# A change to a kernel

A Trainium2 kernel in Tile for eight cores. Each change is traced through the code before it is run; then its result is given, and at the end why.

## The inputs

From the reference program:

~~~python
D_MODEL = 1024
BATCH = 1
SEQ = 1024
DEPTH = 1
CHUNK = 64
D_MIX = D_MODEL
M_HEADS = 4
M_WIDTH = D_MIX // 2
M_HEAD_DIM = M_WIDTH // M_HEADS
CONV_K = 4
A_HEAD_DIM = 64
A_WIDTH = D_MIX - M_WIDTH
A_HEADS = A_WIDTH // A_HEAD_DIM
A_KV_HEADS = 2
A_GROUPS = A_HEADS // A_KV_HEADS
WINDOW = 128
W_CHUNKS = WINDOW // CHUNK
REL_BUCKETS = 32
REL_MAX_DIST = 128
N_GROUPS = 4
EXPERTS_PER_GROUP = 4
N_EXPERTS = N_GROUPS * EXPERTS_PER_GROUP
TOP_K_INNER = 2
D_EXPERT = 512
RMS_EPS = 1e-6
PROJ_SIZES = (M_WIDTH, M_WIDTH, M_WIDTH, M_WIDTH, M_HEADS, M_HEADS,
              A_WIDTH, A_KV_HEADS * A_HEAD_DIM, A_KV_HEADS * A_HEAD_DIM)
PROJ_WIDTH = sum(PROJ_SIZES)
F_GATE_OFFSET = 4 * M_WIDTH + M_HEADS
kernel_name = "hymba_mlstm_swa_sink_hier_moe"
_drawn_inputs = setup_float32
def setup_float32(seed: int = 0) -> dict:
    key = jax.random.key(0)
    ks = jax.random.split(key, 20)
    f32 = jnp.float32
    nrm = lambda k, shape, sc: jax.random.normal(k, shape, f32) * sc
    b_in = nrm(ks[2], (DEPTH, PROJ_WIDTH), 0.02)
    b_in = b_in.at[:, F_GATE_OFFSET:F_GATE_OFFSET + M_HEADS].add(jnp.linspace(3.0, 6.0, M_HEADS))
    return {
        "x": nrm(ks[0], (BATCH, SEQ, D_MODEL), 1.0),
        "norm_mix": 1.0 + nrm(ks[1], (DEPTH, D_MODEL), 0.02),
        "w_in": nrm(ks[3], (DEPTH, D_MODEL, PROJ_WIDTH), D_MODEL ** -0.5),
        "b_in": b_in,
        "conv_qk": nrm(ks[4], (DEPTH, CONV_K, 2 * M_WIDTH), CONV_K ** -0.5),
        "mlstm_norm": 1.0 + nrm(ks[5], (DEPTH, M_WIDTH), 0.02),
        "sinks": nrm(ks[6], (DEPTH, A_HEADS), 0.5),
        "rel_bias": nrm(ks[7], (REL_BUCKETS, A_HEADS), 0.5),
        "w_out": nrm(ks[8], (DEPTH, D_MIX, D_MODEL), D_MIX ** -0.5),
        "norm_ffn": 1.0 + nrm(ks[9], (DEPTH, D_MODEL), 0.02),
        "w_grp": nrm(ks[10], (DEPTH, D_MODEL, N_GROUPS), D_MODEL ** -0.5),
        "b_grp": nrm(ks[11], (DEPTH, N_GROUPS), 0.01),
        "w_er": nrm(ks[12], (DEPTH, D_MODEL, N_EXPERTS), D_MODEL ** -0.5),
        "b_er": nrm(ks[13], (DEPTH, N_EXPERTS), 0.01),
        "w_gate": nrm(ks[14], (DEPTH, N_EXPERTS, D_MODEL, D_EXPERT), D_MODEL ** -0.5),
        "w_up": nrm(ks[15], (DEPTH, N_EXPERTS, D_MODEL, D_EXPERT), D_MODEL ** -0.5),
        "w_down": nrm(ks[16], (DEPTH, N_EXPERTS, D_EXPERT, D_MODEL), D_EXPERT ** -0.5),
        "norm_final": 1.0 + nrm(ks[17], (D_MODEL,), 0.02),
    }
def setup_float32(seed=0):
    import zlib
    import numpy as np
    out = dict(_drawn_inputs(seed))
    spreads = {}
    factors = {'mlstm_norm': 3.302,
     'sinks': 8.0,
     'b_grp': 15.47,
     'b_er': 20.486,
     'norm_final': 8.258,
     'norm_ffn': 3.346}
    for name, (base, spread) in spreads.items():
        noise = np.random.default_rng([zlib.crc32(name.encode()), seed]).standard_normal(out[name].shape)
        drawn = base * np.exp(spread * noise) if base else spread * noise
        out[name] = __import__('jax').numpy.asarray(drawn.astype(out[name].dtype))
    for name, factor in factors.items():
        out[name] = (out[name] * factor).astype(out[name].dtype)
    return out
def setup_inputs():
    return {k: jnp.asarray(v).astype(jnp.bfloat16) for k, v in setup_float32(0).items()}
~~~

## The kernel

This version passes the check below. Parts that the changes do not touch are left out, as marked.

~~~python
import numpy as np
import ml_dtypes
import concourse.bass as bass
from concourse import mybir
from concourse.replica_groups import PhysicalAddress, get_dma_mask_from_physical, logical_to_physical_core_id
from concourse.kernels.custom_comms.mesh import tile_mesh_allgather_device, tile_mesh_alltoall_device
BF = mybir.dt.bfloat16
F32 = mybir.dt.float32
F16 = mybir.dt.float16
U32 = mybir.dt.uint32
AF = mybir.ActivationFunctionType
ALU = mybir.AluOpType
AX = mybir.AxisListType
G = [list(range(8))]
EIGHT = ("core_a", "core_b", "hbm")
NEG = -1.0e30
NW = 3
KAPPA = 0.25 * 128.0 ** -0.5
def input_shard_spec():
    return {
        "rel_bias": (None, ("core_a", "core_b")),
        "sinks": (None, ("core_a", "core_b")),
    }
def _buckets():
    def small(n):
        if n < 8:
            return n
        for lim, b in ((12, 8), (16, 9), (23, 10), (32, 11), (46, 12), (64, 13), (91, 14)):
            if n < lim:
                return b
        return 15
    return [small(abs(i - 191)) + (16 if i > 191 else 0) for i in range(320)]
def _consts():
# ... lines 34 to 40 left out
    for i, k in enumerate(_buckets()):
        oh[k, i] = 1.0
    pt = np.zeros((8, 128, 2), np.float32)
    for p in range(8):
        pt[p, :, 0] = p % 2
        pt[p, :, 1] = 0.0 if p % 2 else NEG
    bf = ml_dtypes.bfloat16
    return b.astype(bf), oh.astype(bf), pt
def kernel(tc, ins, outs):
    nc = tc.nc
    V, S, T, PL, SY = nc.vector, nc.scalar, nc.tensor, nc.gpsimd, nc.sync
# ... lines 52 to 55 left out
    bias_d = nc.dram_tensor("bias_scr", [128, 2, 320], BF)
# ... lines 57 to 61 left out
    with tc.sbuf_pool(name="sb", bufs=1) as sb, tc.sbuf_pool(name="wk", bufs=2) as wk:
        from contextlib import ExitStack
        es_p = ExitStack()
        pp = es_p.enter_context(tc.psum_pool(name="ps", bufs=8))
        psp = [pp]
        es_a = ExitStack()
        es_b = ExitStack()
        PERS = {"iou", "rbf", "onesq", "cbs", "rows", "cfs", "xown", "nffb", "nfin", "wo", "wg0", "wg1", "wu0", "wu1", "wd0", "wd1", "onesf",
                "onesb", "epst", "cols", "rb", "wr", "wrf", "wr2", "mra", "mrm"}
        es_1 = ExitStack()
        P1 = {"xa0", "xa1", "xa2", "xa3", "xh", "wqk", "wgv", "wat", "wog", "dg", "Rb", "bb", "xT", "wgvh", "wgvl", "wath", "wogh", "wogl", "wogp", "wqp"} | {f"wqk{a}{c}" for a in "hl" for c in range(2)}
        cur = [es_a.enter_context(tc.sbuf_pool(name="pa", bufs=1))]
        pa1 = es_1.enter_context(tc.sbuf_pool(name="pa1", bufs=1))
        def mk(name, shape, dt=F32):
            return (sb if name in PERS else pa1 if name in P1 else cur[0]).tile(shape, dt, name=name, tag=name)
        def ps(shape=(128, 512), dt=F32):
            return psp[0].tile(list(shape), dt, name="psb", tag="psb")
        S.preload_act_table_set("natural_log_exp_and_others")
        cb = mk("cbs", [128, 352], BF)
        SY.dma_start(out=cb[:], in_=cb_d[:, :])
        identb, ut = cb[:, 0:128], cb[:, 128:256]
        rowa = mk("rowa", [8, 128], BF)
        SY.dma_start(out=rowa[:], in_=ins["norm_mix"][0].rearrange("(a b) -> a b", b=128))
        xt_ = []
        for j in range(4):
            t = mk(f"xa{j}", [128, 1024], BF)
            SY.dma_start(out=t[:], in_=x_d[bass.ds(half * 512 + 128 * j, 128), :])
            xt_.append(t)
        w_d = ins["w_in"][0].rearrange("(k p) c -> p k c", p=128)
        wqk = mk("wqk", [128, 8, 256], BF)
# ... lines 92 to 96 left out
        rows = mk("rows", [32, 128], BF)
# ... lines 98 to 103 left out
        def wload(dst, c0, n):
            SY.dma_start(out=dst, in_=w_d[:, :, bass.ds(c0, n)])
        def bload(dst, c0, n):
            SY.dma_start(out=dst, in_=ins["b_in"][:, bass.ds(c0, n)].to_broadcast([128, n]))
# ... lines 108 to 113 left out
        bload(bb[:, 8:136], head * 128 + 1024, 128)
        SY.dma_start(out=rows[0:8, :], in_=ins["norm_ffn"][0].rearrange("(a b) -> a b", b=128))
        SY.dma_start(out=rows[8:12, :], in_=ins["mlstm_norm"][0].rearrange("(a b) -> a b", b=128))
        SY.dma_start(out=rows[12:14, :], in_=ins["b_in"][0, 0:1024].rearrange("(a b) -> a b", b=512)[:, bass.ds(head * 128, 128)])
        SY.dma_start(out=rows[14:18, :], in_=ins["conv_qk"][0, :, bass.ds(head * 128, 128)])
        SY.dma_start(out=rows[18:22, :], in_=ins["conv_qk"][0, :, bass.ds(head * 128 + 512, 128)])
        wload(wat[:, :, 0:128], head * 128 + 2056, 128)
        wload(wat[:, :, 128:192], kvh * 64 + 2568, 64)
# ... lines 122 to 126 left out
        bload(bb[:, 200:328], head * 128 + 1536, 128)
        SY.dma_start(out=bb[:, 328:456], in_=ins["mlstm_norm"][:, bass.ds(head * 128, 128)].to_broadcast([128, 128]))
        SY.dma_start(out=oh[:], in_=oh_d[:, :])
        SY.dma_start(out=relb[:], in_=ins["rel_bias"][:, :])
        SY.dma_start(out=flag[:], in_=pt_d[bass.ds(pid, 1), :, :].rearrange("a p c -> (a p) c"))
        SY.dma_start(out=sink[:], in_=ins["sinks"][:, :].to_broadcast([128, 2]))
        xown = mk("xown", [128, 1024], BF)
        wr = mk("wr", [128, 8, 20], BF)
        rb = mk("rb", [128, 20], BF)
        nffb = mk("nffb", [128, 1024], BF)
        nfin = mk("nfin", [128, 1024], BF)
        es_m = ExitStack()
        es_m.enter_context(tc.manual_schedule(engines={mybir.EngineType.SP, mybir.EngineType.PE, mybir.EngineType.Activation, mybir.EngineType.DVE}))
        onesf = mk("onesf", [128, 128], F32)
        V.memset(onesf[:], 1.0)
        onesq = mk("onesq", [128, 128], BF)
        PL.memset(onesq[:], 1.0)
        onesb = mk("onesb", [1, 128], BF)
        V.memset(onesb[:], 1.0)
        epst = mk("epst", [128, 2], F32)
        V.memset(epst[:, 0:1], 1e-6)
        V.memset(epst[:, 1:2], 1.0)
        eps, one = epst[:, 0:1], epst[:, 1:2]
        fum = mk("fum", [65, 512], F32)
        PL.memset(fum[:], 0.0)
# ... lines 152 to 156 left out
        PL.memset(one5[:], 1.0)
        cf = mk("cfs", [128, 224], F32)
        PL.tensor_copy(cf[:, 0:128], cb[:, 0:128])
        PL.tensor_copy(cf[:, 128:224], cb[:, 256:352])
        identf, iota64, iota16, grp16 = cf[:, 0:128], cf[:, 128:192], cf[:, 192:208], cf[:, 208:224]
        iou = mk("iou", [128, 32], U32)
        PL.tensor_copy(iou[:], cb[:, 320:352])
        wrf = mk("wrf", [128, 8, 24], F32)
        PL.memset(wrf[:], 0.0)
        rbf = mk("rbf", [128, 24], F32)
# ... lines 167 to 170 left out
        def warm(n):
            for _ in range(n):
                T.matmul(wmp[:, 0:128], identb, identb, start=True, stop=True)
# ... lines 174 to 180 left out
        def xtrans(t):
            p = ps([128, 8, 128], BF)
            for k in range(8):
                T.transpose(p[:, k, :], xs[t][:, k * 128:(k + 1) * 128], identb)
            xp[t] = p
            if t:
                (S.copy if t % 2 else V.tensor_copy)(xT[:, :, t * 128:(t + 1) * 128], p[:])
        def xcopy0():
            V.tensor_copy(xT[:, :, 0:128], xp[0][:])
# ... lines 190 to 205 left out
        def stat(t):
            j = wk.tile([128, 1024], BF, name="junk")
            S.activation(j[:], xs[t][:], AF.Square, accum_out=ss[:, t:t + 1])
# ... lines 209 to 213 left out
        def qk_mm(c, k):
            for i, w in enumerate((wqkh[c], wqkl[c])):
                T.matmul(pqk[c][:], w[:, k, :], xT[:, k, 128:640], start=(k == 0 and i == 0), stop=(k == 7 and i == 1))
        def k_hi(k):
            V.tensor_scalar(wqkh[1][:, k, :], wqk[:, k, 128:256], nm_c[:, k:k + 1], None, ALU.mult)
# ... lines 219 to 230 left out
        j = wk.tile([128, 1024], BF, name="junk")
# ... lines 232 to 248 left out
        def halo(c):
            for k in range(8):
                for i, w in enumerate((wqkh[c], wqkl[c])):
                    T.matmul(ph[c][:], w[:, k, :], xT[:, k, 64:128], start=(k == 0 and i == 0), stop=(k == 7 and i == 1))
# ... lines 253 to 266 left out
        cols = mk("cols", [128, 32], F32)
# ... lines 268 to 278 left out
        def cw(c, j):
            return cols[:, 22 + 4 * c + j:23 + 4 * c + j]
        def pre_in(c):
            V.tensor_mul(pre[c][:, 3:515], pqk[c][:], Rb[:, 128:640])
            V.tensor_mul(pre[c][:, 0:3], ph[c][:, 61:64], Rb[:, 125:128])
            V.tensor_scalar(pre[c][:, 0:3], pre[c][:, 0:3], cols[:, 20 + c:21 + c], flag[:, 0:1], ALU.add, ALU.mult)
            V.tensor_scalar(pre[c][:, 0:3], pre[c][:, 0:3], cols[:, 20 + c:21 + c], None, ALU.subtract)
        def conv_tap0(c):
            S.activation(cvs[c][:], pre[c][:, 0:512], AF.Identity, scale=cw(c, 0), bias=csum[:, c:c + 1])
        def conv_step(c, j):
            V.scalar_tensor_tensor(cvs[c][:], pre[c][:, j:j + 512], cw(c, j), cvs[c][:], ALU.mult, ALU.add)
# ... lines 290 to 293 left out
        for t in range(4):
            T.matmul(pg_[0:33, t * 128:(t + 1) * 128], gl[:, t, :], identf, start=True, stop=True)
        for k in range(4, 8):
            qk_mm(0, k)
        halo(0)
        SY.dma_start(out=rb[:, 0:4], in_=ins["b_grp"][:, :].to_broadcast([128, 4]))
        SY.dma_start(out=rb[:, 4:20], in_=ins["b_er"][:, :].to_broadcast([128, 16]))
        SY.dma_start(out=wr[:, :, 0:4], in_=ins["w_grp"][0].rearrange("(k p) c -> p k c", p=128))
        SY.dma_start(out=wr[:, :, 4:20], in_=ins["w_er"][0].rearrange("(k p) c -> p k c", p=128))
        wown = pa1.tile([128, 1024], BF, name="wown", tag="xa0")
        SY.dma_start(out=wown[:], in_=ins["w_out"][0, bass.ds(pid * 128, 128), :])
        wo = mk("wo", [128, 8, 1024], BF)
        wo_d = ins["w_out"][0].rearrange("(k p) c -> p k c", p=128)
        for j in range(4):
            SY.dma_start(out=wo[:, 2 * j:2 * j + 2, :], in_=wo_d[:, 2 * j:2 * j + 2, :])
        SY.dma_start(out=xown[:], in_=x_d.rearrange("(a s) d -> s a d", s=8)[bass.ds(pid, 1), :, :].rearrange("s a d -> (s a) d"))
        SY.dma_start(out=nffb[:], in_=ins["norm_ffn"][:, :].to_broadcast([128, 1024]))
        wath = mk("wath", [128, 8, 256], F16)
        PL.tensor_tensor(wath[:], wat[:], nmb.to_broadcast([128, 8, 256]), ALU.mult)
        relt = mk("relt", [32, 2, 128], BF)
        PL.tensor_copy(relt[:], relb[:].rearrange("p (h o) -> p h o", o=1).to_broadcast([32, 2, 128]))
        wogp = pa1.tile([128, 8, 128], F32, name="wogp", tag="wqp")
        wogh, wogl = mk("wogh", [128, 8, 128], BF), mk("wogl", [128, 8, 128], BF)
        PL.tensor_tensor(wogp[:], wog[:], nmb.to_broadcast([128, 8, 128]), ALU.mult)
        S.copy(wogh[:], wogp[:])
        PL.tensor_sub(wogl[:], wogp[:], wogh[:])
        nfb = nf_c.rearrange("p (a c) -> p a c", c=1)
        PL.tensor_tensor(wrf[:, :, 0:4], wr[:, :, 0:4], nfb.to_broadcast([128, 8, 4]), ALU.mult)
        PL.tensor_tensor(wrf[:, :, 8:24], wr[:, :, 4:20], nfb.to_broadcast([128, 8, 16]), ALU.mult)
        wr2 = mk("wr2", [128, 8, 2, 24], BF)
        PL.tensor_copy(wr2[:, :, 0, :], wrf[:])
        PL.tensor_sub(wr2[:, :, 1, :], wrf[:], wr2[:, :, 0, :])
        PL.tensor_copy(rbf[:, 0:4], rb[:, 0:4])
        PL.tensor_copy(rbf[:, 8:24], rb[:, 4:20])
        for j in range(1, 4):
            conv_step(1, j)
# ... lines 330 to 341 left out
        BW = SY.dma_start(out=bias_d[:, :, :], in_=bsk[:])
        bias = mk("bias", [128, 2, 192], BF)
        SY.dma_start(out=bias[:], in_=bass.AP(bias_d, 127, [[639, 128], [320, 2], [1, 192]]))
        wg, wu, wd = [], [], []
        def load_expert(e, after=None):
            for nm, lst, shp, src in (("wg", wg, [128, 8, 512], "w_gate"), ("wu", wu, [128, 8, 512], "w_up"), ("wd", wd, [128, 4, 1024], "w_down")):
                t = mk(f"{nm}{e}", shp, BF)
                d = SY.dma_start(out=t[:], in_=ins[src][0, bass.ds(pid * 2 + e, 1)].rearrange("a (k p) f -> p (a k) f", p=128))
                if after is not None:
                    tc.add_manual_dep(d.ins, after.ins.name, mybir.DependencyInfo(mybir.DependencyClass.Sync, mybir.DependencyReason.DATA), reason="late weights")
                lst.append(t)
            return d
# ... lines 354 to 361 left out
        def zt(t):
            return za[2][:, 0, :] if t == 0 else za[(t - 1) // 2][:, (t - 1) % 2, :]
        def att_proj(ts):
            p = ps([128, 2, 256])
            c0 = 128 if ts[0] == 0 else 0
            n = len(ts)
            for m, t in enumerate(ts):
                for k in range(8):
                    T.matmul(p[:, m, c0:256], xT[:, k, t * 128:(t + 1) * 128], wath[:, k, c0:256], start=(k == 0 and m == 0), stop=(k == 7 and m == n - 1))
            return p
        def att_out(p, ts):
            for m, t in enumerate(ts):
                c0 = 128 if t == 0 else 0
                S.activation(zt(t)[:, c0:192], p[:, m, c0:192], AF.Copy, scale=rstd[:, t:t + 1])
            for m, t in enumerate(ts):
                V.scalar_tensor_tensor(zv[t][:], p[:, m, 192:256], rstd[:, t:t + 1], bb[:, 136:200], ALU.mult, ALU.add)
# ... lines 378 to 404 left out
        woT = pa1.tile([128, 8, 128], BF, name="woT", tag="xa1")
# ... lines 406 to 418 left out
        call = mk("call", [128, 8, 154], F32)
        tile_mesh_allgather_device(tc, call[:], cx[:], "R p f -> S p R f", replica_groups=G)
        att_out(a34, (3, 4))
        att_out(a0, (0,))
# ... lines 423 to 425 left out
        PL.tensor_copy(bias0[:, :, 64:192], bias[:, :, 64:192])
        PL.tensor_scalar(bias0[:, :, 0:64], bias[:, :, 0:64], flag[:, 1:2], None, ALU.add)
        sinkf = mk("sinkf", [128, 4, 2], F32)
        for i in range(4):
            PL.tensor_copy(sinkf[:, i, :], sink[:])
        ww2 = sb.tile([128, 8, 2, 24], BF, name="ww2", tag="wrf")
        PL.tensor_copy(ww2[:, :, 0, :], call[:, :, 130:154])
        PL.tensor_sub(ww2[:, :, 1, :], call[:, :, 130:154], ww2[:, :, 0, :])
        pq = pp.tile([64, 2, 512], F16, name="psq", tag="psb")
# ... lines 435 to 439 left out
            S.activation(aqT[:, h, :], pq[:, h, :], AF.Identity, bias=bcol[:, h:h + 1])
        pkk = pp.tile([64, 640], F16, name="pskk", tag="psb")
        for t in range(5):
            T.transpose(pkk[:, t * 128:(t + 1) * 128], zt(t)[:, 128:192], id16[:])
        akT = mk("akT", [64, 640], F16)
        V.tensor_scalar(akT[:], pkk[:], bcol[:, 2:3], None, ALU.add)
        S.activation(pre[0][:, 0:512], cvs[0][:], AF.Tanh, scale=0.5)
        V.scalar_tensor_tensor(qk[0][:], pre[0][:, 0:512], 1.0, cvs[0][:], ALU.add, ALU.mult)
        Mb = ps()
        T.matmul(Mb[:], onesf[64:65, :], Mr, start=True, stop=True)
        po_ = ps([128, 4, 128])
        def o_proj(t):
            sl = slice(128 + t * 128, 256 + t * 128)
            for k in range(8):
                for i, w in enumerate((wogh, wogl)):
                    T.matmul(po_[:, t, :], xT[:, k, sl], w[:, k, :], start=(k == 0 and i == 0 and t == 0), stop=(k == 7 and i == 1 and t == 3))
        o_proj(0)
        mx = mk("mx", [128, 4, 2], F32)
# ... lines 458 to 463 left out
        PT = mk("PTa", [128, 8, 256], F16)
        psc = {}
        def score_mm(i):
            psc[i] = ps([128, 2, 192])
            T.matmul(psc[i][:], identb, (bias0 if i == 0 else bias)[:], start=True, stop=False)
            for h in range(2):
                T.matmul(psc[i][:, h, :], aqT[:, h, i * 128:(i + 1) * 128], akT[:, 64 + 128 * i:256 + 128 * i], start=False, stop=(h == 1))
        def row_max(b):
            r = slice(4 * b, 4 * b + 4)
            mxb = mx[:, 2 * b:2 * b + 2, :].rearrange("p a b -> p (a b)")
            skb = sinkf[:, 2 * b:2 * b + 2, :].rearrange("p a b -> p (a b)")
            for i in (2 * b, 2 * b + 1):
                V.tensor_reduce(mx[:, i, :], psc[i][:], AX.X, ALU.max)
            V.scalar_tensor_tensor(mxb, mxb, 0.125, skb, ALU.mult, ALU.max)
            V.tensor_scalar(nmx[:, r], mxb, -1.0, None, ALU.mult)
            V.tensor_add(es[:, r], skb, nmx[:, r])
        def soft_exp(b):
            for g in range(4 * b, 4 * b + 4):
                S.activation(Pm[:, g, 64:256], psc[g // 2][:, g % 2, :], AF.Exp, scale=0.125, bias=nmx[:, g:g + 1], accum_out=sm[:, g:g + 1])
        D = []
# ... lines 484 to 496 left out
        def w_mm(b):
            w = 512 - 128 * b
            p = ps()
            T.matmul(p[:, 0:w], kT[:, b * 128:(b + 1) * 128], qT[:, b * 128:512], start=True, stop=True)
            t = mk(f"W{b}", [128, w], F32)
            V.tensor_mul(t[:], p[:, 0:w], D[b][:])
            Wt.append(t)
# ... lines 504 to 509 left out
        to = cvs[1][:].rearrange("p (a c) -> p a c", a=4)
        nd1 = cur[0].tile([128, 4, 129], F32, name="nd1", tag="pre0")
        nd = cur[0].tile([128, 4, 129], F32, name="nd", tag="pre1")
# ... lines 513 to 523 left out
        def intra(j):
            o = pn[j // 2][:, (j % 2) * 129:(j % 2) * 129 + 129]
            for b in range(j + 1):
                T.matmul(o, Wt[b][:, (j - b) * 128:(j - b + 1) * 128], vaug[:, b, 8:137], start=(b == 0), stop=(b == j))
        def pt_mm(i):
            p = pp.tile([128, 2, 256], F16, name="pspt", tag="psb")
            for h in range(2):
                for u in range(2):
                    T.transpose(p[:, h, u * 128:(u + 1) * 128], Pm[:, 2 * i + h, u * 128:(u + 1) * 128], id16[:])
            (S.copy if i % 2 else V.tensor_copy)(PT[:, 2 * i:2 * i + 2, :], p[:])
# ... lines 534 to 540 left out
        def nd1_out(j):
            S.activation(nd1[:, j, :], pn[j // 2][:, (j % 2) * 129:(j % 2) * 129 + 129], AF.Copy, scale=ab[:, 0, j:j + 1])
# ... lines 543 to 547 left out
        S.activation(to, to, AF.Tanh, scale=0.5)
# ... lines 549 to 554 left out
        for j in range(4):
            V.scalar_tensor_tensor(nd[:, j, :], pin[j // 2][:, j % 2, :], ab[:, 1, j:j + 1], nd1[:, j, :], ALU.mult, ALU.add)
            jk = wk.tile([128, 128], F32, name="jk")
# ... lines 558 to 567 left out
        mixa = cur[0].tile([128, 4, 128], F32, name="mixa", tag="cv0")
# ... lines 569 to 572 left out
        for i in range(4):
            for h in range(2):
                T.matmul(po[:, 2 * i + h, :], PT[:, 2 * i + h, 0:128], zv[i][:], start=True, stop=False)
                T.matmul(po[:, 2 * i + h, :], PT[:, 2 * i + h, 128:256], zv[i + 1][:], start=False, stop=True)
        es_1.close()
        cur[0] = es_a.enter_context(tc.sbuf_pool(name="pa2", bufs=1, reuse_waits="tile"))
        mixm = mk("mixm", [128, 4, 128], F32)
        V.tensor_tensor(mixm[:], to, hs[:].rearrange("p (a o) -> p a o", o=1).to_broadcast([128, 4, 128]), ALU.mult)
        mrm = mk("mrm", [64, 8, 128], F32)
        tile_mesh_alltoall_device(tc, mrm[:], mixm[:], "R (q S) i f -> S (i q) R f", replica_groups=G, stream="mixm")
        mixw = V.tensor_tensor(mixa[:].rearrange("p i (h d) -> p i h d", h=2),
                        po[:].rearrange("p (i h) d -> p i h d", h=2),
                        rs[:].rearrange("p (i h o) -> p i h o", h=2, o=1).to_broadcast([128, 4, 2, 64]), ALU.mult)
        mra = mk("mra", [64, 8, 128], F32)
        tile_mesh_alltoall_device(tc, mra[:], mixa[:], "R (q S) i f -> S (i q) R f", replica_groups=G, stream="mixa")
        load_expert(1, mixw)
        SY.dma_start(out=nfin[:], in_=ins["norm_final"].rearrange("(a d) -> a d", a=1).to_broadcast([128, 1024]))
        es_a.close()
        cur[0] = es_b.enter_context(tc.sbuf_pool(name="pb", bufs=1, reuse_waits="tile"))
        wk2 = es_b.enter_context(tc.sbuf_pool(name="wk2", bufs=2, reuse_waits="tile"))
        es_p.close()
        psp[0] = es_b.enter_context(tc.psum_pool(name="ps6", bufs=6, reuse_waits="tile"))
        pacc = es_b.enter_context(tc.psum_pool(name="ps2", bufs=2, reuse_waits="tile"))
        po3 = [pacc.tile([128, 512], F32, name="po3", tag="po3") for hf in range(2)]
        H = (slice(0, 512), slice(512, 1024))
        pl = ps()
        pxo = ps([128, 8, 128], BF)
        for k in range(8):
            T.transpose(pxo[:, k, :], xown[:, k * 128:(k + 1) * 128], identb)
        for hf in range(2):
            T.matmul(po3[hf][:], identb, xown[:, H[hf]], start=True, stop=False)
        xoT = mk("xoT", [128, 8, 128], BF)
        S.copy(xoT[:], pxo[:])
        def mix_in(part, mr):
            mTh = mk(f"mTh{part}", [128, 4, 128], BF)
            mTl = mk(f"mTl{part}", [128, 4, 128], BF)
            p = ps([128, 4, 128])
            for h in range(4):
                for hf in range(2):
                    T.transpose(p[:, h, hf * 64:(hf + 1) * 64], mr[:, 2 * h + hf, :], identf[0:64, 0:64])
            S.copy(mTh[:], p[:])
            V.tensor_sub(mTl[:], p[:], mTh[:])
            return mTh, mTl
        def mix_mm(part, mTh):
            for hf in range(2):
                for k in range(4):
                    T.matmul(po3[hf][:], mTh[:, k, :], wo[:, 4 * part + k, H[hf]], start=False, stop=(part == 1 and k == 3))
        def mix_logits(part, mT):
            for i, mt in enumerate(mT):
                for k in range(4):
                    T.matmul(pl[:, 0:48], mt[:, k, :], ww2[:, 4 * part + k].rearrange("p a c -> p (a c)"), start=False, stop=(part == 1 and i == 1 and k == 3))
        for k in range(8):
            T.matmul(pl[:, 0:48], xoT[:, k, :], wr2[:, k].rearrange("p a c -> p (a c)"), start=(k == 0), stop=False)
        mT0 = mix_in(0, mrm)
        mix_mm(0, mT0[0])
        mT1 = mix_in(1, mra)
        mix_logits(0, mT0)
        mix_mm(1, mT1[0])
        mix_logits(1, mT1)
        wm2 = ps()
        def warm2(n):
            for _ in range(n):
                T.matmul(wm2[:, 0:128], identb, identb, start=True, stop=True)
        warm2(36)
        s2 = mk("s2", [128, 4], F32)
        x1 = mk("x1", [128, 1024], F32)
        hw = mk("hw", [128, 1024], F32)
        j = wk2.tile([128, 512], F32, name="junkf", bufs=1)
        S.activation(j[:], po3[0][:], AF.Square, accum_out=s2[:, 0:1])
        V.tensor_copy(x1[:, H[0]], po3[0][:])
        V.tensor_scalar(s2[:, 0:1], s2[:, 0:1], 1.0 / 1024, 1e-6, ALU.mult, ALU.add)
        PL.tensor_mul(hw[:, H[0]], x1[:, H[0]], nffb[:, H[0]])
        S.activation(j[:], po3[1][:], AF.Square, accum_out=s2[:, 1:2])
        S.activation(s2[:, 2:3], s2[:, 1:2], AF.Ln, bias=s2[:, 0:1], scale=1.0 / 1024)
        S.activation(s2[:, 2:3], s2[:, 2:3], AF.Exp, scale=-0.5)
        S.copy(x1[:, H[1]], po3[1][:])
        r2 = s2[:, 2:3]
        PL.tensor_mul(hw[:, H[1]], x1[:, H[1]], nffb[:, H[1]])
        hn2 = mk("hn2", [128, 1024], BF)
        S.activation(hn2[:, H[0]], hw[:, H[0]], AF.Copy, scale=r2)
# ... lines 653 to 667 left out
        A = mk("A", [128, 2, 16], BF)
# ... lines 669 to 677 left out
        NS = 16 * NW
        rke = rk[:].rearrange("p (s e o) -> p e s o", e=2, o=1)
        Pk = [mk(f"Pk{e}", [128, 8, 32], BF) for e in range(2)]
        Pk2 = mk("Pk2", [128, 2, 8, 16], BF)
        def place(out, e, c0, n):
            V.tensor_tensor(out, rke[:, e].to_broadcast([128, 8, n]),
                            iota64[:, c0 + 1:c0 + n + 1].rearrange("p (o c) -> p o c", o=1).to_broadcast([128, 8, n]), ALU.is_equal)
        place(Pk[0][:], 0, 0, 32)
        place(Pk[1][:], 1, 0, 32)
        def pk(e, w):
            return Pk[e][:, :, w * 16:(w + 1) * 16] if w < 2 else Pk2[:, e]
        pn = ps()
        for i in range(2):
            T.matmul(pn[:, 0:16], onesq[:], A[:, i, :], start=(i == 0), stop=(i == 1))
        cnt = mk("cnt", [16, 16], F32)
        S.copy(cnt[:], pn[0:16, 0:16])
        cntr = mk("cntr", [16, 8, 2], F32)
        tile_mesh_alltoall_device(tc, cntr[:], cnt[:].rearrange("p (s e) -> p s e", e=2), replica_groups=G, stream="cnt")
        rcv = []
        for e in range(3):
            shp = [128, 8, 8, 32] if e < 2 else [128, 8, 8, 2, 16]
            snd = mk(f"snd{e}", shp, BF)
            if e == 2:
                place(Pk2[:, 0], 0, 32, 16)
                place(Pk2[:, 1], 1, 32, 16)
            for k in range(8):
                p = ps()
                T.matmul(p[:, 0:256], hn2[:, k * 128:(k + 1) * 128], (Pk[e][:].rearrange("p s c -> p (s c)") if e < 2 else Pk2[:].rearrange("p e s c -> p (e s c)")), start=True, stop=True)
                cp = S.copy if k % 2 else V.tensor_copy
                if e < 2:
                    cp(snd[:, :, k, :], p[:, 0:256].rearrange("p (s c) -> p s c", s=8))
                else:
                    cp(snd[:, :, k].rearrange("p s e c -> p e s c"), p[:, 0:256].rearrange("p (e s c) -> p e s c", e=2, s=8))
            r = mk(f"rcv{e}", shp, BF)
            pat = "p r k c -> p r (k c)" if e < 2 else "p r k e c -> p r (k e c)"
            tile_mesh_alltoall_device(tc, r[:].rearrange(pat), snd[:].rearrange(pat), replica_groups=G, stream=f"x{e}")
            rcv.append(r)
        def tok(e, k, w0):
            return rcv[e][:, :, k, :] if w0 == 0 else rcv[2][:, :, k, e, :]
        pg = mk("pg", [128, 4], F32)
        V.tensor_scalar(pg[:, 3:4], g8[:, 0:1], -1.0, None, ALU.mult)
        ge = mk("ge", [128, 4], F32)
        S.activation(ge[:], lg[:, 0:4], AF.Exp, bias=pg[:, 3:4], accum_out=pg[:, 0:1])
        w2 = mk("w2", [128, 4], F32)
        V.tensor_sub(w2[:, 0:1], e8[:, 1:2], e8[:, 0:1])
        S.activation(w2[:, 1:2], w2[:, 0:1], AF.Exp)
        Pg = mk("Pg", [128, 2, NW, 8, 16], BF)
        V.tensor_scalar(w2[:, 2:3], w2[:, 1:2], 1.0, None, ALU.add)
        V.tensor_mul(w2[:, 2:3], w2[:, 2:3], pg[:, 0:1])
        V.reciprocal(w2[:, 2:3], w2[:, 2:3])
        V.tensor_mul(w2[:, 3:4], w2[:, 2:3], w2[:, 1:2])
        gw = mk("gw", [128, 16], F32)
        V.tensor_scalar(gw[:], A[:, 0, :], w2[:, 2:3], None, ALU.mult)
        V.scalar_tensor_tensor(gw[:], A[:, 1, :], w2[:, 3:4], gw[:], ALU.mult, ALU.add)
        gwe = gw[:].rearrange("p (s e o) -> p e s o", e=2, o=1)
        for e in range(2):
            for w in range(NW):
                V.tensor_tensor(Pg[:, e, w], pk(e, w), gwe[:, e].to_broadcast([128, 8, 16]), ALU.mult)
        cmx = mk("cmx", [16, 2], F32)
        V.tensor_reduce(cmx[:], cntr[:].rearrange("p r e -> p e r"), AX.X, ALU.max)
        cmi = mk("cmi", [16, 4], U32)
        V.tensor_copy(cmi[:, 0:2], cmx[:])
        V.tensor_reduce(cmx[0:1, 0:1], cnt[0:1, :], AX.X, ALU.max)
        V.tensor_copy(cmi[0:1, 2:3], cmx[0:1, 0:1])
        ENG3 = (mybir.EngineType.PE, mybir.EngineType.Activation, mybir.EngineType.DVE)
        YN = ((NW,), (2, NW - 2))
        ysb = [[mk(f"ysb{e}{a}", [128, n, 1024], BF) for a, n in enumerate(YN[e])] for e in range(2)]
        yrc = [[mk(f"yrc{e}{a}", [128, n, 1024], BF) for a, n in enumerate(YN[e])] for e in range(2)]
        PL.memset(ysb[0][0][:, 2:NW, :], 0.0)
        PL.memset(ysb[1][1][:], 0.0)
        def yslot(y, e, w):
            return y[0][0][:, w, :] if e == 0 else y[1][w // 2][:, w % 2, :]
        def ffn(e, w0, nw):
            n = nw * 128
            hT = wk2.tile([128, 4, nw, 8, 16], BF, name=f"hT{nw}")
            for f in range(4):
                pgt, pup = ps([128, 8, nw * 16]), ps([128, 8, nw * 16])
                for pt, wt in ((pgt, wg[e]), (pup, wu[e])):
                    for k in range(8):
                        T.matmul(pt[:], wt[:, k, f * 128:(f + 1) * 128], tok(e, k, w0), start=(k == 0), stop=(k == 7))
                sg = wk2.tile([128, 8, nw * 16], F32, name=f"sg{nw}")
                S.activation(sg[:], pgt[:], AF.Silu)
                V.tensor_mul(hT[:, f].rearrange("p w r c -> p r w c"), sg[:].rearrange("p r (w c) -> p r w c", c=16),
                             pup[:].rearrange("p r (w c) -> p r w c", c=16))
            pd = [[ps() for hf in range(2)] for w in range(nw)]
            for f in range(4):
                for w in range(nw):
                    for hf in range(2):
                        T.matmul(pd[w][hf][:], hT[:, f, w].rearrange("p r c -> p (r c)"), wd[e][:, f, hf * 512:(hf + 1) * 512], start=(f == 0), stop=(f == 3))
            for w in range(nw):
                for hf in range(2):
                    (S.copy if hf else V.tensor_copy)(yslot(ysb, e, w0 + w)[:, hf * 512:(hf + 1) * 512], pd[w][hf][:])
        def combine(e, w0, w1):
            for w in range(w0, w1):
                for hf in range(2):
                    T.matmul(po3[hf][:], PTm[:, e * NW + w, :], yslot(yrc, e, w)[:, H[hf]], start=False, stop=(e == 1 and w == NW - 1))
        def back(e, a):
            tile_mesh_alltoall_device(tc, yrc[e][a][:], ysb[e][a][:], "R (S c) g f -> S (R c) g f", replica_groups=G, stream=f"y{e}{a}")
        ffn(0, 0, 2)
        PTm = mk("PTm", [128, 2 * NW, 128], BF)
        for g in range(2 * NW):
            p = ps([128, 128], BF)
            T.transpose(p[:], Pg[:, g // NW, g % NW].rearrange("p s c -> p (s c)"), identb)
            (S.copy if g % 2 else V.tensor_copy)(PTm[:, g, :], p[:])
        need = [nc.values_load(cmi[0:1, e:e + 1], engines=ENG3, min_val=0, max_val=128) for e in range(1)]
        with tc.If(need[0] > 32):
            ffn(0, 2, 1)
        back(0, 0)
        ffn(1, 0, 2)
        back(1, 0)
        need.append(nc.values_load(cmi[0:1, 1:2], engines=ENG3, min_val=0, max_val=128))
        with tc.If(need[1] > 32):
            ffn(1, 2, 1)
        back(1, 1)
        for hf in range(2):
            T.matmul(po3[hf][:], identf, x1[:, H[hf]], start=True, stop=False)
        combine(0, 0, NW)
        ENG5 = ENG3 + (mybir.EngineType.SP, mybir.EngineType.Pool)
        over = nc.values_load(cmi[0:1, 2:3], engines=ENG5, min_val=0, max_val=128)
        with tc.If(over > NS):
            gov = mk("gov", [128, 16], F32)
            V.tensor_scalar(gov[:], rk[:], float(NS) + 0.5, None, ALU.is_ge)
            V.tensor_mul(gov[:], gov[:], gw[:])
            hn2T = cur[0].tile([128, 8, 128], BF, name="hn2T", tag="snd1")
            for k in range(8):
                p = ps([128, 128], BF)
                T.transpose(p[:], hn2[:, k * 128:(k + 1) * 128], identb)
                V.tensor_copy(hn2T[:, k, :], p[:])
            cni = mk("cni", [1, 16], U32)
            V.tensor_copy(cni[:], cnt[0:1, :])
            with tc.For_i(0, 16) as ex:
                mine = nc.values_load(cni[0:1, bass.ds(ex, 1)], engines=ENG5, min_val=0, max_val=128)
                with tc.If(mine > NS):
                    SY.dma_start(out=wg[0][:], in_=ins["w_gate"][0, bass.ds(ex, 1)].rearrange("a (k p) f -> p (a k) f", p=128))
                    SY.dma_start(out=wu[0][:], in_=ins["w_up"][0, bass.ds(ex, 1)].rearrange("a (k p) f -> p (a k) f", p=128))
                    SY.dma_start(out=wd[0][:], in_=ins["w_down"][0, bass.ds(ex, 1)].rearrange("a (k p) f -> p (a k) f", p=128))
                    hO = wk2.tile([128, 4, 128], BF, name="hO")
                    for f in range(4):
                        pgt, pup = ps(), ps()
                        for pt, wt in ((pgt, wg[0]), (pup, wu[0])):
                            for k in range(8):
                                T.matmul(pt[:, 0:128], wt[:, k, f * 128:(f + 1) * 128], hn2T[:, k, :], start=(k == 0), stop=(k == 7))
                        sg = wk2.tile([128, 8, 16], F32, name="sg1")
                        sgf = sg[:].rearrange("p r c -> p (r c)")
                        S.activation(sgf, pgt[:, 0:128], AF.Silu)
                        V.tensor_mul(hO[:, f, :], sgf, pup[:, 0:128])
                    yo = wk2.tile([128, 1024], F32, name="yo", bufs=1)
                    for hf in range(2):
                        p = ps()
                        for f in range(4):
                            T.matmul(p[:], hO[:, f, :], wd[0][:, f, H[hf]], start=(f == 0), stop=(f == 3))
                        V.tensor_scalar(yo[:, H[hf]], p[:], gov[:, bass.ds(ex, 1)], None, ALU.mult)
                        T.matmul(po3[hf][:], identf, yo[:, H[hf]], start=False, stop=False)
        S.preload_act_table_set("natural_log_exp_and_others")
        combine(1, 0, NW)
        s3 = mk("s3", [128, 4], F32)
        xf = cur[0].tile([128, 1024], F32, name="xf", tag="snd0")
        j = wk2.tile([128, 512], F32, name="jf", bufs=1)
        S.activation(j[:], po3[0][:], AF.Square, accum_out=s3[:, 0:1])
        V.tensor_scalar(s3[:, 2:3], s3[:, 0:1], 1.0 / 1024, 1e-6, ALU.mult, ALU.add)
        S.activation(j[:], po3[1][:], AF.Square, accum_out=s3[:, 1:2])
        for hf in range(2):
            V.tensor_mul(xf[:, H[hf]], po3[hf][:], nfin[:, H[hf]])
        S.activation(s3[:, 3:4], s3[:, 1:2], AF.Ln, bias=s3[:, 2:3], scale=1.0 / 1024)
        S.activation(s3[:, 3:4], s3[:, 3:4], AF.Exp, scale=-0.5)
        ob = mk("ob", [128, 1024], BF)
        S.activation(ob[:, H[0]], xf[:, H[0]], AF.Copy, scale=s3[:, 3:4])
        V.tensor_scalar(ob[:, H[1]], xf[:, H[1]], s3[:, 3:4], None, ALU.mult)
        oa = cur[0].tile([128, 7, 1024], BF, name="oall", tag="oall")
        with tc.collective(replica_groups=G, shared_outs=[oa[:, g, :] for g in range(7)], sems=7, stream="out") as cc:
            for arm in tc.SwitchCoreId([mybir.EngineType.Pool], n=256):
                me = int(arm.logical)
# ... lines 850 to 852 left out
                def mask(r):
                    return get_dma_mask_from_physical(logical_to_physical_core_id(base + r, arm.node_id_4), root)
                r = me - base
                if r:
                    cc.remote_dma(oa[:, r - 1, :], ob[:], remote_sem=cc.sems[r - 1], pid=dst.pnc, routing_id=dst.rid, dma_engine_mask=mask(r))
                else:
                    cc.wait_entry_barrier(synchronizes=[])
                    for g in range(7):
# ... lines 861 to 869 left out
~~~

## The check

Each version is built for the chip and then run in the instruction-level simulator with its race detector on. The run must end, and the outputs must be finite and agree with the reference within bounds. A version can fail by a data race, a semaphore race, a deadlock, NaN or inf, wrong values, a read of memory that it has not written, or a refusal by the build. The simulator fills memory that was never written with NaN and refuses most reads of bytes that still belong to an earlier tile. Tile gives a tile its slot at its first write; tiles of one tag take their slots in the order in which the code first writes them, while other ready work may be reordered; a deadlock over slots is found when the kernel is built. The race detector takes semaphore waits and drains, with what follows from them, as order. Queue order serves between TensorE's matmuls and transposes, except in the row-tile case below; on another engine it does not order a compute instruction's write after an earlier compute instruction's read, whatever the distance. It also counts as data races, when nothing orders them, two engines on one PSUM bank and 32-partition quadrant, reads included; two matmuls from different row tiles of one tiling mode into one bank and quadrant; and two Pool instructions in which different Q7 cores both read or both write the same 16 partitions, the cores being counted from each operand's start partition. A wait on an engine's compute instruction covers its earlier compute instructions. Most reads of SBUF or PSUM bytes last written under another tensor's name are refused, padding included.

## Change 1, to the kernel above

~~~diff
--- before.py
+++ after.py
@@ -67,7 +67,7 @@
         es_a = ExitStack()
         es_b = ExitStack()
         PERS = {"iou", "rbf", "onesq", "cbs", "rows", "cfs", "xown", "nffb", "nfin", "wo", "wg0", "wg1", "wu0", "wu1", "wd0", "wd1", "onesf",
-                "onesb", "epst", "cols", "rb", "wr", "wrf", "wr2", "mra", "mrm"}
+                "onesb", "epst", "cols", "rb", "wr", "wrf", "wr2", "xoT", "mra", "mrm"}
         es_1 = ExitStack()
         P1 = {"xa0", "xa1", "xa2", "xa3", "xh", "wqk", "wgv", "wat", "wog", "dg", "Rb", "bb", "xT", "wgvh", "wgvl", "wath", "wogh", "wogl", "wogp", "wqp"} | {f"wqk{a}{c}" for a in "hl" for c in range(2)}
         cur = [es_a.enter_context(tc.sbuf_pool(name="pa", bufs=1))]
@@ -443,6 +443,11 @@
             T.transpose(pkk[:, t * 128:(t + 1) * 128], zt(t)[:, 128:192], id16[:])
         akT = mk("akT", [64, 640], F16)
         V.tensor_scalar(akT[:], pkk[:], bcol[:, 2:3], None, ALU.add)
+        pxo = ps([128, 8, 128], BF)
+        for k in range(8):
+            T.transpose(pxo[:, k, :], xown[:, k * 128:(k + 1) * 128], identb)
+        xoT = mk("xoT", [128, 8, 128], BF)
+        V.tensor_copy(xoT[:], pxo[:])
         S.activation(pre[0][:, 0:512], cvs[0][:], AF.Tanh, scale=0.5)
         V.scalar_tensor_tensor(qk[0][:], pre[0][:, 0:512], 1.0, cvs[0][:], ALU.add, ALU.mult)
         Mb = ps()
@@ -596,13 +601,8 @@
         po3 = [pacc.tile([128, 512], F32, name="po3", tag="po3") for hf in range(2)]
         H = (slice(0, 512), slice(512, 1024))
         pl = ps()
-        pxo = ps([128, 8, 128], BF)
-        for k in range(8):
-            T.transpose(pxo[:, k, :], xown[:, k * 128:(k + 1) * 128], identb)
         for hf in range(2):
             T.matmul(po3[hf][:], identb, xown[:, H[hf]], start=True, stop=False)
-        xoT = mk("xoT", [128, 8, 128], BF)
-        S.copy(xoT[:], pxo[:])
         def mix_in(part, mr):
             mTh = mk(f"mTh{part}", [128, 4, 128], BF)
             mTl = mk(f"mTl{part}", [128, 4, 128], BF)
@@ -624,8 +624,8 @@
         for k in range(8):
             T.matmul(pl[:, 0:48], xoT[:, k, :], wr2[:, k].rearrange("p a c -> p (a c)"), start=(k == 0), stop=False)
         mT0 = mix_in(0, mrm)
+        mT1 = mix_in(1, mra)
         mix_mm(0, mT0[0])
-        mT1 = mix_in(1, mra)
         mix_logits(0, mT0)
         mix_mm(1, mT1[0])
         mix_logits(1, mT1)
@@ -694,12 +694,9 @@
         cntr = mk("cntr", [16, 8, 2], F32)
         tile_mesh_alltoall_device(tc, cntr[:], cnt[:].rearrange("p (s e) -> p s e", e=2), replica_groups=G, stream="cnt")
         rcv = []
-        for e in range(3):
+        def pack(e):
             shp = [128, 8, 8, 32] if e < 2 else [128, 8, 8, 2, 16]
             snd = mk(f"snd{e}", shp, BF)
-            if e == 2:
-                place(Pk2[:, 0], 0, 32, 16)
-                place(Pk2[:, 1], 1, 32, 16)
             for k in range(8):
                 p = ps()
                 T.matmul(p[:, 0:256], hn2[:, k * 128:(k + 1) * 128], (Pk[e][:].rearrange("p s c -> p (s c)") if e < 2 else Pk2[:].rearrange("p e s c -> p (e s c)")), start=True, stop=True)
@@ -712,6 +709,8 @@
             pat = "p r k c -> p r (k c)" if e < 2 else "p r k e c -> p r (k e c)"
             tile_mesh_alltoall_device(tc, r[:].rearrange(pat), snd[:].rearrange(pat), replica_groups=G, stream=f"x{e}")
             rcv.append(r)
+        pack(0)
+        pack(1)
         def tok(e, k, w0):
             return rcv[e][:, :, k, :] if w0 == 0 else rcv[2][:, :, k, e, :]
         pg = mk("pg", [128, 4], F32)
@@ -730,6 +729,8 @@
         V.tensor_scalar(gw[:], A[:, 0, :], w2[:, 2:3], None, ALU.mult)
         V.scalar_tensor_tensor(gw[:], A[:, 1, :], w2[:, 3:4], gw[:], ALU.mult, ALU.add)
         gwe = gw[:].rearrange("p (s e o) -> p e s o", e=2, o=1)
+        place(Pk2[:, 0], 0, 32, 16)
+        place(Pk2[:, 1], 1, 32, 16)
         for e in range(2):
             for w in range(NW):
                 V.tensor_tensor(Pg[:, e, w], pk(e, w), gwe[:, e].to_broadcast([128, 8, 16]), ALU.mult)
@@ -737,61 +738,75 @@
         V.tensor_reduce(cmx[:], cntr[:].rearrange("p r e -> p e r"), AX.X, ALU.max)
         cmi = mk("cmi", [16, 4], U32)
         V.tensor_copy(cmi[:, 0:2], cmx[:])
+        V.tensor_reduce(cmx[0:1, 1:2], cmx[0:1, 0:2], AX.X, ALU.max)
+        V.tensor_copy(cmi[0:1, 3:4], cmx[0:1, 1:2])
         V.tensor_reduce(cmx[0:1, 0:1], cnt[0:1, :], AX.X, ALU.max)
         V.tensor_copy(cmi[0:1, 2:3], cmx[0:1, 0:1])
         ENG3 = (mybir.EngineType.PE, mybir.EngineType.Activation, mybir.EngineType.DVE)
-        YN = ((NW,), (2, NW - 2))
-        ysb = [[mk(f"ysb{e}{a}", [128, n, 1024], BF) for a, n in enumerate(YN[e])] for e in range(2)]
-        yrc = [[mk(f"yrc{e}{a}", [128, n, 1024], BF) for a, n in enumerate(YN[e])] for e in range(2)]
-        PL.memset(ysb[0][0][:, 2:NW, :], 0.0)
-        PL.memset(ysb[1][1][:], 0.0)
+        ysb = [mk(f"ysb{e}", [128, 2, 1024], BF) for e in range(3)]
+        yrc = [mk(f"yrc{e}", [128, 2, 1024], BF) for e in range(3)]
+        PL.memset(ysb[2][:], 0.0)
         def yslot(y, e, w):
-            return y[0][0][:, w, :] if e == 0 else y[1][w // 2][:, w % 2, :]
-        def ffn(e, w0, nw):
-            n = nw * 128
-            hT = wk2.tile([128, 4, nw, 8, 16], BF, name=f"hT{nw}")
-            for f in range(4):
-                pgt, pup = ps([128, 8, nw * 16]), ps([128, 8, nw * 16])
-                for pt, wt in ((pgt, wg[e]), (pup, wu[e])):
-                    for k in range(8):
-                        T.matmul(pt[:], wt[:, k, f * 128:(f + 1) * 128], tok(e, k, w0), start=(k == 0), stop=(k == 7))
-                sg = wk2.tile([128, 8, nw * 16], F32, name=f"sg{nw}")
-                S.activation(sg[:], pgt[:], AF.Silu)
-                V.tensor_mul(hT[:, f].rearrange("p w r c -> p r w c"), sg[:].rearrange("p r (w c) -> p r w c", c=16),
-                             pup[:].rearrange("p r (w c) -> p r w c", c=16))
+            return y[e][:, w, :] if w < 2 else y[2][:, e, :]
+        def gate_up(e, f, out, cols):
+            n = out.shape[2]
+            pgt, pup = ps(), ps()
+            for pt, wt in ((pgt, wg[e]), (pup, wu[e])):
+                for k in range(8):
+                    T.matmul(pt[:, 0:8 * n], wt[:, k, f * 128:(f + 1) * 128], cols(k), start=(k == 0), stop=(k == 7))
+            sg = wk2.tile([128, 256], F32, name="sg")
+            S.activation(sg[:, 0:8 * n], pgt[:, 0:8 * n], AF.Silu)
+            V.tensor_mul(out, sg[:, 0:8 * n].rearrange("p (r c) -> p r c", r=8), pup[:, 0:8 * n].rearrange("p (r c) -> p r c", r=8))
+        def down(e, hT, w0, nw):
             pd = [[ps() for hf in range(2)] for w in range(nw)]
             for f in range(4):
                 for w in range(nw):
                     for hf in range(2):
-                        T.matmul(pd[w][hf][:], hT[:, f, w].rearrange("p r c -> p (r c)"), wd[e][:, f, hf * 512:(hf + 1) * 512], start=(f == 0), stop=(f == 3))
+                        T.matmul(pd[w][hf][:], hT[:, f, :, w * 16:(w + 1) * 16], wd[e][:, f, H[hf]], start=(f == 0), stop=(f == 3))
             for w in range(nw):
                 for hf in range(2):
-                    (S.copy if hf else V.tensor_copy)(yslot(ysb, e, w0 + w)[:, hf * 512:(hf + 1) * 512], pd[w][hf][:])
-        def combine(e, w0, w1):
-            for w in range(w0, w1):
+                    (S.copy if hf else V.tensor_copy)(yslot(ysb, e, w0 + w)[:, H[hf]], pd[w][hf][:])
+        def ffn(e, between=None):
+            hT = wk2.tile([128, 4, 8, 32], BF, name="hT")
+            for f in range(4):
+                gate_up(e, f, hT[:, f], lambda k: rcv[e][:, :, k, :])
+                if between and f == 1:
+                    between()
+            down(e, hT, 0, 2)
+        def extra(e):
+            hX = mk(f"hX{e}", [128, 4, 8, 16], BF)
+            V.memset(hX[:], 0.0)
+            for f in range(4):
+                gate_up(e, f, hX[:, f, :, 0:8], lambda k: rcv[2][:, :, k, e, 0:8])
+            with tc.If(need[e] > 40):
+                for f in range(4):
+                    gate_up(e, f, hX[:, f, :, 8:16], lambda k: rcv[2][:, :, k, e, 8:16])
+            down(e, hX, 2, 1)
+        def combine(e, ws, last=False):
+            for w in ws:
                 for hf in range(2):
-                    T.matmul(po3[hf][:], PTm[:, e * NW + w, :], yslot(yrc, e, w)[:, H[hf]], start=False, stop=(e == 1 and w == NW - 1))
-        def back(e, a):
-            tile_mesh_alltoall_device(tc, yrc[e][a][:], ysb[e][a][:], "R (S c) g f -> S (R c) g f", replica_groups=G, stream=f"y{e}{a}")
-        ffn(0, 0, 2)
+                    T.matmul(po3[hf][:], PTm[:, e * NW + w, :], yslot(yrc, e, w)[:, H[hf]], start=False, stop=last)
+        def back(e):
+            tile_mesh_alltoall_device(tc, yrc[e][:], ysb[e][:], "R (S c) g f -> S (R c) g f", replica_groups=G, stream=f"y{e}")
+        ffn(0, lambda: pack(2))
+        back(0)
+        ffn(1)
+        back(1)
+        need = [nc.values_load(cmi[0:1, e:e + 1], engines=ENG3, min_val=0, max_val=128) for e in range(2)]
+        most = nc.values_load(cmi[0:1, 3:4], engines=ENG3, min_val=0, max_val=128)
         PTm = mk("PTm", [128, 2 * NW, 128], BF)
         for g in range(2 * NW):
             p = ps([128, 128], BF)
             T.transpose(p[:], Pg[:, g // NW, g % NW].rearrange("p s c -> p (s c)"), identb)
             (S.copy if g % 2 else V.tensor_copy)(PTm[:, g, :], p[:])
-        need = [nc.values_load(cmi[0:1, e:e + 1], engines=ENG3, min_val=0, max_val=128) for e in range(1)]
-        with tc.If(need[0] > 32):
-            ffn(0, 2, 1)
-        back(0, 0)
-        ffn(1, 0, 2)
-        back(1, 0)
-        need.append(nc.values_load(cmi[0:1, 1:2], engines=ENG3, min_val=0, max_val=128))
-        with tc.If(need[1] > 32):
-            ffn(1, 2, 1)
-        back(1, 1)
+        with tc.If(most > 32):
+            for e in range(2):
+                with tc.If(need[e] > 32):
+                    extra(e)
+        back(2)
         for hf in range(2):
             T.matmul(po3[hf][:], identf, x1[:, H[hf]], start=True, stop=False)
-        combine(0, 0, NW)
+        combine(0, (0, 1))
         ENG5 = ENG3 + (mybir.EngineType.SP, mybir.EngineType.Pool)
         over = nc.values_load(cmi[0:1, 2:3], engines=ENG5, min_val=0, max_val=128)
         with tc.If(over > NS):
@@ -817,8 +832,8 @@
                         for pt, wt in ((pgt, wg[0]), (pup, wu[0])):
                             for k in range(8):
                                 T.matmul(pt[:, 0:128], wt[:, k, f * 128:(f + 1) * 128], hn2T[:, k, :], start=(k == 0), stop=(k == 7))
-                        sg = wk2.tile([128, 8, 16], F32, name="sg1")
-                        sgf = sg[:].rearrange("p r c -> p (r c)")
+                        sg = wk2.tile([128, 256], F32, name="sg")
+                        sgf = sg[:, 0:128]
                         S.activation(sgf, pgt[:, 0:128], AF.Silu)
                         V.tensor_mul(hO[:, f, :], sgf, pup[:, 0:128])
                     yo = wk2.tile([128, 1024], F32, name="yo", bufs=1)
@@ -829,7 +844,9 @@
                         V.tensor_scalar(yo[:, H[hf]], p[:], gov[:, bass.ds(ex, 1)], None, ALU.mult)
                         T.matmul(po3[hf][:], identf, yo[:, H[hf]], start=False, stop=False)
         S.preload_act_table_set("natural_log_exp_and_others")
-        combine(1, 0, NW)
+        combine(1, (0, 1))
+        combine(0, (2,))
+        combine(1, (2,), True)
         s3 = mk("s3", [128, 4], F32)
         xf = cur[0].tile([128, 1024], F32, name="xf", tag="snd0")
         j = wk2.tile([128, 512], F32, name="jf", bufs=1)
~~~

### Trace

1. Hunks in order.
 - `PERS` gains "xoT", so that 2048-byte tile moves to pool `sb`.
 - After `akT`: `pxo` (tag psb, pool `ps`, 8 slots), eight transposes of `xown`, and `V.tensor_copy(xoT...)`.
 - The same block leaves the `ps6` phase, where `S.copy` did the evacuation.
 - `mT1 = mix_in(1, mra)` moves ahead of `mix_mm(0, ...)`.
 - The packing loop becomes `pack(e)`. `pack(0)` and `pack(1)` are called in place, and the `Pk2` placements move to just before `Pg`.
 - `cmx[0:1, 1:2]` and `cmi[0:1, 3:4]` gain a maximum over both local experts.
 - `ysb`/`yrc` become three tiles [128,2,1024]. `ffn` splits into `gate_up`, `down`, `ffn`, `extra`.
 - Tags hT2, hT1, sg2, sg1 go; hT, sg, hX0, hX1 arrive.
 - `back` has streams y0, y1, y2; `combine` takes a list of windows. The overflow path uses tag sg.

2. Early `xoT`: who writes `xown` before the transposes? `SY.dma_start(out=xown[:], ...)` is written well before, beside the `wo` loads, so the data dependency is on an earlier instruction of the SP list. `identb` is part of `cb`, loaded at the start. `xoT` is written whole by the copy and read in the later phase from `sb`, which stays open throughout. Its name and tag occur once. VectorE may read bf16 from PSUM, and its output is SBUF. Nothing unwritten is read.

3. Can the extra PSUM tile close a slot cycle? `pxo` is [128,8,128] bf16, 2048 bytes, one bank. The two preceding tiles in view are `pq`, drained by `S.activation(aqT...)`, and `pkk`, drained by `V.tensor_scalar(akT...)`; both drains are written before `pxo`'s first transpose. So two slots become free without any later instruction. `pxo` is released by its V copy, which stands before `Mb` and everything after it. Neither PE nor DVE order makes it wait for later work. It never stays live across `po_` or `psc`, so no cycle forms.

4. Does the move overfill SBUF? During the first phase `sb` grows by 2048 bytes. In the later phase `xoT` moves from `pb` to `sb`, net zero there. Many first-phase shapes are in left-out lines, so that total cannot be formed; it remains a residual risk.

5. Later phase, PE order. With `mix_in(1, mra)` early, live psb tiles are `pl` plus two `p`, three of six. The accumulations into `po3` and `pl` keep flags: `pl` starts with `start=(k == 0)` on the `xoT` matmuls; the stop is in `mix_logits(1)`, still last. `mra`'s all-to-all depends on nothing from this phase, so waiting for it earlier only delays.

6. `pack` and `Pk2`. `pack(2)` reads `Pk2[:]`; both `place(Pk2[:, e], e, 32, 16)` calls now stand before `Pg` uses `pk(e, 2)`, and `pack(2)` runs inside `ffn(0)` after f=1. `rcv` is appended 0, 1, 2, so `rcv[2]` exists before `extra`. `place` reads `rke` and `iota64`, both long written. The exchange is outside every `If`, so all eight cores join x2, y0, y1, y2 regardless of their counts. No core can be left waiting on a conditional send.

7. The new count. `cmx` [16,2] is copied to `cmi[:, 0:2]` first; then row 0's two values, say 30 and 37, reduce to 37 in column 1, copied to `cmi[0,3]`; then column 0 is overwritten by the `cnt` maximum. `need[1]` reads `cmi[0,1]`=37, taken earlier. `most`=37. Could the reduce with output inside its input go wrong? It reads two elements and emits one at the end, so the result follows its reads. The other hazards on `cmx` are tracked by Tile.

8. `gate_up` shapes. For `ffn`: `out`=`hT[:, f]` is [128,8,32], n=32, 8n=256 fp32, 1 KiB in a bank. The moving operand `rcv[e][:, :, k, :]` is [128,8,32], 256 columns; output `pt[:, 0:256]` is flat in the same order. For `extra`: n=8, 64 columns, from `rcv[2][:, :, k, e, 0:8]`. Operand ranks differ here (flat output, 3-D moving), where the earlier code matched them. Element counts agree and the hardware takes multi-dimensional patterns; whether the builder demands equal ranks is not in a printed line. The `tensor_mul` has one PSUM input, `pup`, and one SBUF input, `sg`, which is legal. Only columns just written are read.

9. `down`. The stationary operand is `hT[:, f, :, w*16:(w+1)*16]`: 8 runs of 16, pitch 32 elements, 128 columns, M=128. Row order is r*16+c, as the old flattened `p (r c)` gave. For `hX`, w=0, columns 0:16 are contiguous. Four `pd` tiles at most, plus nothing held, fit six slots. With w=1 in `ffn`, slots 16..31 come from the second half of each 32; `Pg` uses the same window through `pk(e, 1)`. The mapping agrees.

10. `pack(2)` in the middle of `ffn(0)`: after f=1 its `pgt`, `pup` are consumed by ACT and DVE. Eight single tiles follow, each drained by its copy. No tile is held across, so no slot deadlock. `hT` has two buffers and is allocated per call; only `ffn(0)` and `ffn(1)` take it.

11. `extra` in the conditionals. `V.memset(hX)` zeroes all 4×8×16 elements; columns 0:8 are then written, 8:16 only when `need[e] > 40`. With need=37, slots 32..39 cover all tokens and 8:16 stay zero: finite. With need=45, the inner block fills them. Thresholds check: 32+8=40. Instructions inside run on PE, ACT and DVE, the engines of `ENG3` that hold the registers. `hX0` is first written inside the block, as `gov` is in another.

12. `ysb[2]`: the Pool memset clears both halves before the block; `down(e, hX, 2, 1)` writes `ysb[2][:, e, :]`. `back(2)` then sends either zeros or results. `ysb[0]`, `ysb[1]` get both windows and both halves from `ffn`. Every byte sent is written. In `yrc`, `yslot` uses the same index, so window 2 of expert e lands in `yrc[2][:, e, :]`.

13. `combine`: `start=True` by the x1 matmul, then expert 0 windows 0,1, the overflow additions, expert 1 windows 0,1, then window 2 of each. Six windows once each, g = e*3+w matching `PTm`. `stop` falls on the last for both halves. The reads of `po3` follow.

14. Space in the later phase: hT1 (2×1024) and sg1 (2×512) disappear, hX adds 2×1024, ysb and yrc keep six rows each. It shrinks by 1 KiB. The overflow path's `sg[:, 0:128]` is written before its read.

15. Weighing: no race, cycle, unwritten read or index error was found. The riskiest new access is the conditional half of `hX`, closed by `V.memset(hX[:], 0.0)`. What remains open is whether the build accepts the differing ranks in `matmul` and the strided 3-D stationary operand, and 2 KiB more in a first phase of unseen total. The forecast is a pass, with a build refusal the most likely alternative.

Verdict before the run: it passes the check (chance of passing: 77 in 100).

### Result

The version was refused by the build.

~~~text
AssertionError: matmul: the stationary operand (lhsT) lowers to [[1024, 128], [32, 8], [1, 16]], which must be a [K, M] pattern with exactly one free dimension (got 3 dims including the partition dim); slice or rearrange lhsT so its free dims merge (the compiler back end: "RHS AP can only have one free dimension")
~~~

## Trying a fix

Step 15 left open the strided 3-D stationary operand of step 9: hT[:, f, :, w * 16:(w + 1) * 16] lowers to [[1024, 128], [32, 8], [1, 16]], whose 32-element pitch cannot merge runs of 16. Storing hT window-major makes each window one contiguous run of 128 elements.

~~~diff
--- before.py
+++ after.py
@@ -750,5 +750,6 @@
             return y[e][:, w, :] if w < 2 else y[2][:, e, :]
         def gate_up(e, f, out, cols):
-            n = out.shape[2]
+            nw, c = out.shape[2], out.shape[3]
+            n = nw * c
             pgt, pup = ps(), ps()
             for pt, wt in ((pgt, wg[e]), (pup, wu[e])):
@@ -757,5 +758,5 @@
             sg = wk2.tile([128, 256], F32, name="sg")
             S.activation(sg[:, 0:8 * n], pgt[:, 0:8 * n], AF.Silu)
-            V.tensor_mul(out, sg[:, 0:8 * n].rearrange("p (r c) -> p r c", r=8), pup[:, 0:8 * n].rearrange("p (r c) -> p r c", r=8))
+            V.tensor_mul(out, sg[:, 0:8 * n].rearrange("p (r w c) -> p r w c", w=nw, c=c), pup[:, 0:8 * n].rearrange("p (r w c) -> p r w c", w=nw, c=c))
         def down(e, hT, w0, nw):
             pd = [[ps() for hf in range(2)] for w in range(nw)]
@@ -763,12 +764,12 @@
                 for w in range(nw):
                     for hf in range(2):
-                        T.matmul(pd[w][hf][:], hT[:, f, :, w * 16:(w + 1) * 16], wd[e][:, f, H[hf]], start=(f == 0), stop=(f == 3))
+                        T.matmul(pd[w][hf][:], hT[:, f, w].rearrange("p r c -> p (r c)"), wd[e][:, f, H[hf]], start=(f == 0), stop=(f == 3))
             for w in range(nw):
                 for hf in range(2):
                     (S.copy if hf else V.tensor_copy)(yslot(ysb, e, w0 + w)[:, H[hf]], pd[w][hf][:])
         def ffn(e, between=None):
-            hT = wk2.tile([128, 4, 8, 32], BF, name="hT")
+            hT = wk2.tile([128, 4, 2, 8, 16], BF, name="hT")
             for f in range(4):
-                gate_up(e, f, hT[:, f], lambda k: rcv[e][:, :, k, :])
+                gate_up(e, f, hT[:, f].rearrange("p w r c -> p r w c"), lambda k: rcv[e][:, :, k, :])
                 if between and f == 1:
                     between()
@@ -778,9 +779,9 @@
             V.memset(hX[:], 0.0)
             for f in range(4):
-                gate_up(e, f, hX[:, f, :, 0:8], lambda k: rcv[2][:, :, k, e, 0:8])
+                gate_up(e, f, hX[:, f, :, 0:8].rearrange("p r (w c) -> p r w c", w=1), lambda k: rcv[2][:, :, k, e, 0:8])
             with tc.If(need[e] > 40):
                 for f in range(4):
-                    gate_up(e, f, hX[:, f, :, 8:16], lambda k: rcv[2][:, :, k, e, 8:16])
-            down(e, hX, 2, 1)
+                    gate_up(e, f, hX[:, f, :, 8:16].rearrange("p r (w c) -> p r w c", w=1), lambda k: rcv[2][:, :, k, e, 8:16])
+            down(e, hX[:].rearrange("p f (w r) c -> p f w r c", w=1), 2, 1)
         def combine(e, ws, last=False):
             for w in ws:
~~~

Each window of hT is now 8 times 16 adjacent elements, so the stationary operand has one free dimension of 128. The product is written through the r, w, c view that the passing kernel used, and tile sizes do not change. The gate_up matmuls were traced before the refused line. Still hidden are the first-phase space total with xoT, the nested conditionals and any race there; a pass stays likelier. Chance of passing: 74 in 100.

The patched version was refused by the build.

~~~text
ValueError: Not enough space for pool "pa1" with 62.28125 kb per partition, max_allocated=0 in MemoryType.SB. There was 61.59375 kb per partition left
Pool allocated at kernel.py:74
~~~

### A second try, on top of the first

The refusal of lhsT is gone and a second fault, hidden by it and open in step 4, shows. pa1 asks for 62.28125 kb per partition and 61.59375 is left, 0.6875 short. The entry "xoT" in PERS set it off: its 8 * 128 * 2 = 2048 bytes now lie in sb during the first phase, where the passing kernel held them in pb; without them 63.59375 would be left. A repair must give back at least 704 bytes while xoT stays early. nfin holds 2048 bytes of sb all along, yet its DMA comes late and its only printed read is in the final scaling. After the pl matmuls xoT is dead, so nfin can take that slot, with its DMA written behind those reads; this frees exactly what xoT took.

~~~diff
--- before.py
+++ after.py
@@ -135,5 +135,4 @@
         rb = mk("rb", [128, 20], BF)
         nffb = mk("nffb", [128, 1024], BF)
-        nfin = mk("nfin", [128, 1024], BF)
         es_m = ExitStack()
         es_m.enter_context(tc.manual_schedule(engines={mybir.EngineType.SP, mybir.EngineType.PE, mybir.EngineType.Activation, mybir.EngineType.DVE}))
@@ -592,5 +591,4 @@
         tile_mesh_alltoall_device(tc, mra[:], mixa[:], "R (q S) i f -> S (i q) R f", replica_groups=G, stream="mixa")
         load_expert(1, mixw)
-        SY.dma_start(out=nfin[:], in_=ins["norm_final"].rearrange("(a d) -> a d", a=1).to_broadcast([128, 1024]))
         es_a.close()
         cur[0] = es_b.enter_context(tc.sbuf_pool(name="pb", bufs=1, reuse_waits="tile"))
@@ -624,4 +622,6 @@
         for k in range(8):
             T.matmul(pl[:, 0:48], xoT[:, k, :], wr2[:, k].rearrange("p a c -> p (a c)"), start=(k == 0), stop=False)
+        nfin = sb.tile([128, 1024], BF, name="nfin", tag="xoT")
+        SY.dma_start(out=nfin[:], in_=ins["norm_final"].rearrange("(a d) -> a d", a=1).to_broadcast([128, 1024]))
         mT0 = mix_in(0, mrm)
         mT1 = mix_in(1, mra)
~~~

sb returns to its former size, so pa1 finds 63.59375 kb for its 62.28125. Both tiles are 2048 bytes per partition, and the DMA overwrites the slot whole. It waits on TensorE reads written earlier, none of which needs a later SP instruction, so no slot cycle forms. Risks are a left-out use of nfin, the nested conditionals of extra and a race not yet reached; a pass remains likelier. Chance of passing: 77 in 100.

The patched version passed the check.

The run confirms both repairs together: the stationary operand is accepted, and the pools fit. It does not show that `nfin` is the only tile that could share the slot. `hX` keeps its 4-D shape, since its 8 runs of 16 adjacent elements merge into one free dimension; only `hT` had to be laid out anew. The patched version was not run on a chip. The patch cures both faults and keeps the change. It gives up an early load: the `nfin` DMA must now follow the TensorE reads of `xoT`.

## Why change 1 failed

The matmul helper requires a [K, M] stationary operand with exactly one free dimension, a rule that the first message states and ascribes to the compiler back end. The first kernel's `[128, 4, nw, 8, 16]` tile, flattened per window, had protected this line.

The second rule is that a pool must fit in what the pools open beside it leave. `xoT` had been protected by being allocated only in `pb`, after `pa1` had closed; `sb` is open beside both.

On a chip. The build refuses this version, so no program exists and nothing reaches a chip.

The trace in hindsight. Step 9 went wrong. It wrote out the failing pattern correctly, "8 runs of 16, pitch 32 elements, 128 columns, M=128", then checked only that the row order r*16+c agreed, and assumed that any pattern of 128 columns may be stationary. Step 15 named "the strided 3-D stationary operand" as open but still forecast a pass. The removed line with `hT[:, f, w].rearrange("p r c -> p (r c)")` beside the new slice showed a flat operand being replaced by one that cannot be flattened.

Step 8 left a different point open, whether the flat output and the 3-D moving operand must have equal ranks, and the refusal did not come from there. The moving `rcv[e][:, :, k, :]` is already multi-dimensional in the first kernel, there with an output of the same rank. The patched version keeps the flat `pt[:, 0:8 * n]` beside it, so the build accepts the difference in ranks.

Step 4 saw the other fault as a risk and rightly said that the total could not be formed from the printed lines. Step 15 carried it along, yet the forecast named only a build refusal in general. The second fault was real and stayed hidden until the first was mended.

Step 14's net of 1 KiB less is right: hT2 and sg2, which it does not list, give way to hT and sg of equal size. That saving lies in the later phase and does nothing for `pa1`.

To carry over. When a change re-lays-out a tile that feeds a matmul as the stationary operand, write the operand's [step, count] pairs and check that its free dims merge into one; a moving operand with several free dims in the same kernel shows nothing about the stationary one. When a tile moves to a pool that stays open longer, count its bytes in every phase it now spans, and look for a tile in that pool whose life does not overlap it.
